# A change to a kernel

A Trainium2 kernel in raw Bass. Each change is traced through the code before it is run; then its result is given, and at the end why.

## The inputs

From the reference program:

~~~python
D_MODEL = 1024
BATCH = 1
SEQ = 256
DEPTH = 2
EPS = 1e-6
ROPE_THETA = 10000.0
D_FF = 2816
GDN_HEADS = 4
GDN_DK = 128
GDN_DV = 128
GDN_CONV = 4
GDN_CHUNK = 64
RET_HEADS = 4
RET_DK = 64
RET_DV = 128
RET_CHUNK = 64
DIL_HEADS = 4
DIL_DH = 128
DIL_PATTERNS = ((128, 1), (512, 4), (2048, 16))
DIFF_HEADS = 4
DIFF_DK = 64
DIFF_DV = 128
Q_BLOCK = 128
GDN_QK_W = GDN_HEADS * GDN_DK
GDN_V_W = GDN_HEADS * GDN_DV
GDN_CONV_W = 2 * GDN_QK_W + GDN_V_W
RET_QK_W = RET_HEADS * RET_DK
RET_V_W = RET_HEADS * RET_DV
IN0_SPLITS = (GDN_CONV_W, GDN_V_W, GDN_HEADS, GDN_HEADS, RET_QK_W, RET_QK_W, RET_V_W, RET_V_W)
IN0_W = sum(IN0_SPLITS)
MIX0_W = GDN_V_W + RET_V_W
DIL_W = DIL_HEADS * DIL_DH
DIFF_QK_W = DIFF_HEADS * 2 * DIFF_DK
DIFF_V_W = DIFF_HEADS * DIFF_DV
IN1_SPLITS = (DIL_W, DIL_W, DIL_W, DIFF_QK_W, DIFF_QK_W, DIFF_V_W)
IN1_W = sum(IN1_SPLITS)
MIX1_W = DIL_W + DIFF_V_W
N_EVEN = (DEPTH + 1) // 2
N_ODD = DEPTH // 2
MIX_WIDTH = 1024
A_GROUPS = 4
CHUNK = 128
def setup_inputs(seed=0):
    out = dict(first_inputs(seed))
    for name, value in second_inputs(seed + 1).items():
        if name != "x":
            out[name + "_2"] = value
    return out
def setup_inputs(seed=0):
    import zlib
    import numpy as np
    out = dict(_drawn_inputs(seed))
    spreads = {}
    factors = {'l1_lambda_k1': 8.271,
     'l1_lambda_k2': 7.46,
     'sgu_ln_b_2': 3.824,
     'rwkv_w2_2': 3.825,
     'nsa_cmp_pos_k_2': 8.0,
     'moe_router_b_2': 4.307,
     'l0_ffn2_norm': 2.779,
     'l1_ffn2_norm': 2.936,
     'rwkv_k_k_2': 2.763,
     'rwkv_gn_b_2': 3.156,
     'nsa_cmp_pos_v_2': 2.91,
     'l1_ffn1_norm': 4.294,
     'l1_mix_norm': 3.362,
     'l1_diff_norm': 3.317}
    for name, (base, spread) in spreads.items():
        noise = np.random.default_rng([zlib.crc32(name.encode()), seed]).standard_normal(out[name].shape)
        drawn = base * np.exp(spread * noise) if base else spread * noise
        out[name] = jnp.asarray(drawn.astype(out[name].dtype))
    for name, factor in factors.items():
        out[name] = (out[name] * factor).astype(out[name].dtype)
    return out
~~~

## The kernel

This version passes the check below. Parts that the changes do not touch are left out, as marked.

~~~python
import math
from contextlib import ExitStack
import numpy as np
import concourse.bass as bass
from concourse import mybir
F32 = mybir.dt.float32
F32R = mybir.dt.float32r
BF16 = mybir.dt.bfloat16
ACT = mybir.ActivationFunctionType
ALU = mybir.AluOpType
AX = mybir.AxisListType
P = 128
SEQ, D_MODEL, D_FF = 256, 1024, 2816
TT = SEQ // P
KT = D_MODEL // P
EXPERTS, D_EXPERT = 8, 1408
EPS = 1e-6
STEP = 3 * D_MODEL
COLS = STEP // KT
SLOTS = 3
PART = STEP // 3
# ... lines 22 to 27 left out
NETWORK = [("ffn", 0), ("delta", 1), ("ffn", 2), ("ffn", 3), ("attention", 4), ("ffn", 5), ("final", 0),
           ("rwkv", 6), ("ffn", 7), ("sparse", 8), ("moe", 9), ("final", 1)]
FF_STEPS, EXPERT_STEPS = D_FF // P, D_EXPERT // P
OUT_STEPS = -(-D_MODEL // COLS)
# ... lines 32 to 35 left out
STEPS = {"ffn": FF_STEPS, "moe": EXPERTS * EXPERT_STEPS + 1, "final": 0, "delta": DELTA_T + DELTA_K + OUT_STEPS,
# ... lines 37 to 40 left out
        self.at, self.width = {}, 0
# ... lines 42 to 60 left out
        self.marks, self.sem, self.name, self.n = marks, sem, name, 0
# ... lines 62 to 74 left out
def network_kernel(nc, x_in, stream, columns_in, rows_in, tables_in, gains_in, out, marks):
    ctx = ExitStack()
    with ctx:
        def sb(name, shape):
            return ctx.enter_context(nc.sbuf_tensor(name, shape, F32))
        def sem(name):
            return ctx.enter_context(nc.semaphore(name))
        ring = sb("ring", [P, SLOTS, STEP])
        X = sb("X", [P, TT, D_MODEL])
# ... lines 84 to 87 left out
            m_back = own.enter_context(nc.sbuf_tensor("m_back", [P, 2 * TT, SEQ], F32R))
        O = sb("O", [P, TT, D_MODEL])
# ... lines 90 to 93 left out
        rms = sb("rms", [P, TT])
        rstd = sb("rstd", [P, TT])
# ... lines 96 to 98 left out
        warm, warm_exp, warm_silu = (sb(n, [P, 1]) for n in ("warm", "warm_exp", "warm_silu"))
        psum = ctx.enter_context(nc.psum_tensor("psum", [P, 8, 512], F32))
        class Arena:
# ... lines 102 to 106 left out
            def __call__(self, name, shape, dtype=F32):
                self.taken += 4 * math.prod(shape[1:])
                return self.own.enter_context(nc.sbuf_tensor(name, shape, dtype))
# ... lines 110 to 113 left out
        with Arena() as take:
            w_hi, w_lo = (take(n, [P, 2, STEP], F32R) for n in ("w_hi", "w_lo"))
            silu, gated = (take(n, [P, 2, SEQ]) for n in ("silu", "gated"))
            act_hi, act_lo = (take(n, [P, 2, SEQ], F32R) for n in ("act_hi", "act_lo"))
            gain_row = take("gain_row", [P, D_MODEL])
# ... lines 119 to 132 left out
        eps, ln_eps, gn_eps, two_eps = (table("eps")[:, i:i + 1] for i in range(4))
# ... lines 134 to 146 left out
        ffn_gated = sem("ffn_gated")
        row_loaded = sem("gain_row_loaded")
        ffn_act_ready = sem("ffn_act_ready")
        stored = sem("out_stored")
# ... lines 151 to 157 left out
        norm, ffn, delta, attn = (stages[n] for n in ("norm", "ffn", "delta", "attention"))
        rwkv, sparse, moe, proj, inverse = (stages[n] for n in ("rwkv", "sparse", "moe", "proj", "inverse"))
        def after(label):
            name, n = marks.get(label, ("norm_tensor", 1))
            return progress[name].sem, n
# ... lines 163 to 193 left out
        first_step, total = [], 0
        for kind, _ in NETWORK:
# ... lines 196 to 250 left out
        def norm_scalar(act, n):
            if n > 0:
                act.activation(warm[:, :], eps, ACT.Sqrt)
            for t in range(TT):
                act.wait_ge(*after(f"x {n} {t}"))
                act.activation(O[:, t, :], X[:, t, :], ACT.Square, scale=D_MODEL ** -0.5,
                               accum_out=squares[:, t:t + 1]).then_inc(*norm.scalar(f"norm {n} squares {t}"))
                act.wait_ge(*after(f"norm {n} squares {t}"))
                act.activation(rms[:, t:t + 1], squares[:, t:t + 1], ACT.Sqrt, bias=eps).then_inc(*norm.scalar(f"norm {n} root {t}"))
# ... lines 260 to 313 left out
        def head_vector(dve, n, pairs=PAIRS):
            hi, lo = operand(n)
# ... lines 316 to 322 left out
        def stats_scalar(act, n):
            act.activation(warm[:, :], eps, ACT.Sqrt)
            for t in range(TT):
                act.wait_ge(*after(f"x {n} {t}"))
                act.activation(O[:, t, :], X[:, t, :], ACT.Square, scale=D_MODEL ** -0.5,
                               accum_out=squares[:, t:t + 1]).then_inc(*norm.scalar(f"norm {n} squares"))
# ... lines 329 to 349 left out
        def turn_tensor(pe, name, stage, tiles, sources, ts=range(TT), warm=(0, 0)):
# ... lines 351 to 363 left out
        def turn_vector(dve, name, stage, tiles, ts=range(TT)):
            for t, q in places(tiles, ts):
                dve.wait_ge(*after(f"{name} hi {t} {q}"))
                at, _ = turned(t, q)
# ... lines 368 to 370 left out
        def turn_scalar(act, name, stage, tiles, ts=range(TT)):
# ... lines 372 to 374 left out
        def wait_hT(eng, name, t=TT - 1, k=KT - 1):
# ... lines 376 to 390 left out
        def proj_tensor(pe, name, g0, kinds, source, tiles=KT, between={}, after_first=None, warm=0, after_tile={}, keep_last=False, begun={}):
# ... lines 392 to 442 left out
        def proj_copies_scalar(act, name, at, kinds, place, between={}, ahead=False, later={}, before={}):
# ... lines 444 to 458 left out
        def proj_copies_vector(dve, name, at, kinds, place, between={}, ahead=False, later={}, lasts=(), row_at=None, scale_of=None):
# ... lines 460 to 501 left out
        def wait_proj(eng, name, kinds, steps=range(99)):
# ... lines 503 to 506 left out
        def out_tensor(pe, name, at, tiles=KT, after_first=None, warm=0, turns=2, begun={}):
# ... lines 508 to 515 left out
        def out_scalar(act, at, name, done, stage, tiles=KT, meanwhile=None, ahead=False, turned=None):
# ... lines 517 to 543 left out
        def out_pool(pool, at, first=0):
# ... lines 545 to 550 left out
        def out_vector(dve, name, at, ahead=1):
# ... lines 552 to 578 left out
        def out_turn_vector(dve, name, at, stage, tiles=KT, meanwhile=None):
# ... lines 580 to 591 left out
        for kind, _ in NETWORK:
# ... lines 593 to 601 left out
        def ffn_tensor(pe, at):
            n, g0, f0 = STEPS[NETWORK[at][0]], first_step[at], ffn_steps_before[at]
# ... lines 604 to 637 left out
            def down(s, sv, first, last):
                g = g0 + s
                pe.wait_ge(lo_last_ready, g0 + sv + 1)
                if not last:
                    pe.wait_ge(ffn_act_ready, f0 + sv + 1)
                if first and after_mixer(at):
                    for i in range(2 * TT):
                        settle_bank(pe, i)
                if last:
                    tiles = [(t, h) for h in range(2) for t in range(TT)]
                    hi, lo = ([x[:, s % 2, t * P:(t + 1) * P] for t in range(TT)] for x in (act_hi, act_lo))
                    pe.wait_ge(ffn_gated, 2 * (f0 + sv) + 2)
                    for some in (tiles[0:2], tiles[2:4]):
                        for t, h in some:
                            for x in (w_hi, w_lo):
                                pe.matmul(psum[:, 2 * t + h, :], hi[t], x[:, g % 2, 2 * D_MODEL + h * 512:2 * D_MODEL + (h + 1) * 512],
                                          start=False, stop=False, skip_group_check=True)
                        pe.wait_ge(ffn_act_ready, f0 + sv + 1)
                        for t, h in some:
                            pe.matmul(psum[:, 2 * t + h, :], lo[t], w_hi[:, g % 2, 2 * D_MODEL + h * 512:2 * D_MODEL + (h + 1) * 512],
                                      start=False, stop=True, skip_group_check=True).then_inc(*ffn.tensor(f"ffn {at} down {t} {h}"))
                    return
                for t, h in [(t, h) for t in range(TT) for h in range(2)]:
                    c = slice(2 * D_MODEL + h * 512, 2 * D_MODEL + (h + 1) * 512)
                    ins = three_passes(pe, psum[:, 2 * t + h, :], [x[:, s % 2, t * P:(t + 1) * P] for x in (act_hi, act_lo)],
                                       [x[:, g % 2, c] for x in (w_hi, w_lo)], first, False)
                ins.then_inc(steps_used, 1)
# ... lines 665 to 683 left out
        def ffn_scalar(act, at):
            n, g0, f0 = STEPS[NETWORK[at][0]], first_step[at], ffn_steps_before[at]
# ... lines 686 to 705 left out
        def ffn_vector(dve, at, factor):
            n, g0, f0 = STEPS[NETWORK[at][0]], first_step[at], ffn_steps_before[at]
# ... lines 708 to 738 left out
        def load_gain_row(act, which):
            act.dma_start(gain_row[:, :], gains_in[which].partition_broadcast(P)).then_inc(row_loaded, 16)
# ... lines 741 to 744 left out
        def final_vector(dve, at):
            for t in range(TT):
                rstd_vector(dve, at, t)
            for t, ins in enumerate(gained(dve, at, X)):
                ins.then_inc(*norm.vector(f"x {at + 1} {t}"))
                for k in range(KT):
                    marks[f"x {at + 1} {t} {k}"] = marks[f"x {at + 1} {t}"]
# ... lines 752 to 861 left out
        def inverse_tensor(pe, name, x, warm=0, meanwhile=None, at_level={}):
# ... lines 863 to 1270 left out
        def delta_scalar(act, at):
# ... lines 1272 to 1281 left out
            def inverse_roots():
                for q in (2, 3, 0, 1):
                    act.wait_ge(*after(f"delta ss {q}"))
                    scale, bias = (float(P), two_eps) if q < 2 else (1.0, eps)
# ... lines 1286 to 1310 left out
            def token_rows(name, c, dst, factor):
# ... lines 1312 to 1314 left out
                for h in range(4):
                    does(f"used delta tok {name} {c}", dst[:, h, :], bank(f"delta tok {name} {c}")[:, h * P:(h + 1) * P], ACT.Copy,
                         scale=factor[:, h:h + 1])
# ... lines 1318 to 1342 left out
            def root(t):
                act.wait_ge(*after(f"delta o sum {t}"))
                does(f"delta o root {t}", d_rms[:, 4 * t:4 * t + 4], d_sum[:, 4 * t:4 * t + 4], ACT.Sqrt, scale=1.0 / P, bias=eps)
# ... lines 1346 to 1405 left out
        def delta_vector(dve, at):
# ... lines 1407 to 1465 left out
            def unit(q):
                dve.wait_ge(*after(f"delta root {q}"))
                qk = d_qkv[:, 2 * q:2 * q + 2, :]
                does(f"delta norm {q}", dve.tensor_tensor, qk, qk, d_square[:, 2 * q:2 * q + 2, :], ALU.mult)
# ... lines 1470 to 1647 left out
        def turn_unit_tensor(pe, stage, label, s, source, warm=0):
# ... lines 1649 to 1731 left out
        def attention_scalar(act, at):
# ... lines 1733 to 1749 left out
            def root(t):
                act.wait_ge(*after(f"attn square sum {t}"))
                does(f"attn root {t}", a_small[:, 16 + 4 * t:20 + 4 * t], a_small[:, 8 + 4 * t:12 + 4 * t], ACT.Sqrt, scale=1.0 / P, bias=eps)
# ... lines 1753 to 1764 left out
            for h in range(HEADS):
                does(f"used attn o {DILATED} 1", O[:, 1, h * P:(h + 1) * P], bank(f"attn o {DILATED} 1")[:, h * P:(h + 1) * P], ACT.Copy,
                     scale=a_max[:, h, 1:2])
# ... lines 1768 to 2287 left out
        def rwkv_tensor(pe, at):
# ... lines 2289 to 2401 left out
            def result(half, c, warm=0):
                b = open_bank(pe, f"rwkv y {half} {c}")
                keep_warm(pe, b, warm)
                pe.wait_ge(*after(f"used rwkv B {half} 1"))
                pe.wait_ge(*after(f"used rwkv sa {half} {c}"))
                for ti in range(2):
                    from_state(b, half, c, ti, r_pm, REC)
                    for _, par, hh, m, v in heads(half, c)[2 * ti:2 * ti + 2]:
                        pe.matmul(b[:, hh * 64:hh * 64 + 64], r_R[half][:, m, :], v, start=c == 0, stop=False)
                        ins = pe.matmul(b[:, hh * 64:hh * 64 + 64], r_B[half][:, m, :], r_sa[:, hh, :], start=False, stop=c == 0 or par == 1)
                ins.then_inc(*rwkv.tensor(f"rwkv y {half} {c}"))
# ... lines 2413 to 2483 left out
        def rwkv_scalar(act, at):
# ... lines 2485 to 2495 left out
            def sigmoids():
                for name, dst, bias in (("w", r_ld, "w0"), ("a", r_a, "a0")):
                    for i in range(2):
                        act.wait_ge(*after(f"rwkv {name} {i}"))
                        for j in range(2):
                            c = 2 * i + j
                            does(f"used rwkv {name} {i}", dst[:, c, :], bank(f"rwkv {name} {i}")[:, j * SEQ:(j + 1) * SEQ], ACT.Sigmoid,
                                 bias=col(bias)[:, c:c + 1])
# ... lines 2504 to 2537 left out
            def group_squares(t):
# ... lines 2539 to 2541 left out
                for g in range(4):
                    does("rwkv sgu var", r_junk[:, g * P:(g + 1) * P], r_tok[:, t, 512 + g * P:512 + (g + 1) * P], ACT.Square,
                         bias=r_gsum[:, 1, 4 * t + g:4 * t + g + 1], accum_out=r_gsum[:, 2, 4 * t + g:4 * t + g + 1])
# ... lines 2545 to 2564 left out
            def root(t, half):
                i = 8 * t + 4 * half
                act.wait_ge(*after(f"rwkv y var {t} {half}"))
                does(f"rwkv y root {t} {half}", r_stat[:, 4, i:i + 4], r_stat[:, 3, i:i + 4], ACT.Sqrt, scale=1.0 / 64, bias=gn_eps)
# ... lines 2569 to 2677 left out
        def rwkv_vector(dve, at):
# ... lines 2679 to 2718 left out
            def group_scale():
                dve.wait_ge(*after("rwkv sgu root"))
# ... lines 2721 to 2740 left out
            def exponents():
                settle()
                does(None, dve.tensor_scalar, r_mid[:, :, :], r_c.rearrange("p c (h t) -> p c h t", h=2)[:, :, :, P - 1], 0.5, None, ALU.mult)
                dve.wait_ge(*after("rwkv kn root"))
# ... lines 2745 to 2811 left out
            def result(half, c):
                dve.wait_ge(*after(f"rwkv y {half} {c}"))
                y, mean = bank(f"rwkv y {half} {c}")[:, 0:SEQ], r_stat[:, 5, 8 * c + 4 * half:8 * c + 4 * half + 4]
                does(None, dve.tensor_reduce, mean, groups(y, 64), AX.X, ALU.add)
                settle()
                does(None, dve.tensor_scalar, mean, mean, 1.0 / 64, None, ALU.mult)
                settle()
                does(f"used rwkv y {half} {c}", dve.tensor_tensor, groups(O[:, c, 512 + 256 * half:768 + 256 * half], 64), groups(y, 64), wide(mean, 64),
                     ALU.subtract)
            def turn(t, q):
                dve.wait_ge(*after(f"rwkv hi {t} {q}"))
                place, _ = turned(t, q)
# ... lines 2824 to 2882 left out
        MOE_STEPS = EXPERTS * EXPERT_STEPS
        UP_BANK, AUX_BANK, DOWN_LAG = 4, 6, 2
        CHUNKS = [(t, h) for t in range(TT) for h in range(2)]
        with Arena() as take:
# ... lines 2887 to 2892 left out
            m_gate = take("m_gate", [P, 2 * TT, 2])
# ... lines 2894 to 2899 left out
            m_router = take("m_router", [P, KT, EXPERTS])
            m_squares = take("m_squares", [P, OUT_STEPS, TT])
            m_partial = take("m_partial", [P, TT])
        with Arena() as take:
            take.beyond_split("x_filler")
            take("x_kept", [P, 8 * SEQ + D_MODEL])
            take("x_rows", [P, 2 * TT * D_MODEL])
            m_xT = take("m_xT", [P, KT, SEQ])
            m_squared = take("m_squared", [P, TT, D_MODEL])
        y_hi, y_lo = (x.rearrange("p k s -> p (k s)").rearrange("p (t d) -> p t d", t=TT) for x in (hT_hi, hT_lo))
        def out_piece(s):
            return slice(s * COLS, min((s + 1) * COLS, D_MODEL))
        def route_turn_tensor(pe, n, p, ts=range(TT)):
            b = open_bank(pe, f"moe turn {p}" if len(ts) == TT else f"moe turn {p} at {ts[0]}")
            for t in ts:
                for i in range(2):
                    k = 2 * p + i
                    pe.wait_ge(*after(f"x {n} {t} {k}"))
                    ins = pe.transpose(b[:, (i * TT + t) * P:(i * TT + t + 1) * P], X[:, t, k * P:(k + 1) * P], ident)
# ... lines 2919 to 2935 left out
        def route_scalar(act, n):
            g0 = moe_first - OUT_STEPS
            def square(s, t):
                c = out_piece(s)
                act.wait_ge(*after(f"x {n} {t} {c.stop // P - 1}"))
                act.activation(m_squared[:, t, c], X[:, t, c], ACT.Square, scale=D_MODEL ** -0.5,
                               accum_out=m_squares[:, s, t:t + 1]).then_inc(*moe.scalar(f"moe square {s} {t}"))
            def rounded(s, t):
                act.wait_ge(*after(f"moe xg {s} {t}"))
                act.activation(hn_hi[:, t, out_piece(s)], O[:, t, out_piece(s)], ACT.Copy).then_inc(*moe.scalar(f"moe hn hi {s} {t}"))
            def root(t):
                act.wait_ge(*after(f"moe square 2 {t}"))
                act.wait_ge(*after("moe partial"))
                act.activation(rms[:, t:t + 1], m_squares[:, 2, t:t + 1], ACT.Sqrt, bias=m_partial[:, t:t + 1]) \
                   .then_inc(*moe.scalar(f"moe root {t}"))
# ... lines 2951 to 2971 left out
        def route_pool(pool, n):
            g0 = moe_first - OUT_STEPS
            def scaled(s, t):
                c = out_piece(s)
                pool.wait_ge(*after(f"x {n} {t} {c.stop // P - 1}"))
                pool.tensor_tensor(O[:, t, c], X[:, t, c], gain_row[:, c], ALU.mult).then_inc(*moe.pool(f"moe xg {s} {t}"))
            def less_rounded(s, t):
                c = out_piece(s)
                pool.wait_ge(*after(f"moe hn hi {s} {t}"))
                pool.tensor_tensor(hn_lo[:, t, c], O[:, t, c], hn_hi[:, t, c].bitcast(F32), ALU.subtract).then_inc(*moe.pool(f"moe hn {s} {t}"))
            split_lo_last(pool, g0 + 1, g0 + 1)
            pool.wait_ge(row_loaded, 16 * sum(kind in ("final", "moe") for kind, _ in NETWORK[:n + 1]))
# ... lines 2984 to 2992 left out
        def router_vector(dve, n):
            dve.tensor_tensor(m_router[:, :, :], col("router").rearrange("p (k e) -> p k e", k=KT), wide(gain_of(n), EXPERTS), ALU.mult) \
               .then_inc(*moe.vector("moe router"))
        turned_ready = sem("moe_turned_ready")
        pick_ready = sem("moe_pick_ready")
        piece_ready = sem("moe_piece_ready")
        even_taken = sem("moe_even_taken")
        odd_taken = sem("moe_odd_taken")
        y_hi_ready = sem("moe_y_hi_ready")
# ... lines 3002 to 3007 stand in the diff
        def groups(tiles):
            return [(x,) for x in range(EXPERTS)] if tiles == 2 else \
                [(0,)] + [tuple(sorted(range(x, min(x + 2, EXPERTS)), key=lambda e: MOE_SET[e])) for x in range(1, EXPERTS, 2)]
        def group_of(e, tiles):
            return next(q for q, xs in enumerate(groups(tiles)) if e in xs)
# ... lines 3013 to 3019 left out
        def place_of(e, tiles):
            return 2 * (e % 2) if tiles == 2 else MOE_SET[e]
# ... lines 3022 to 3034 left out
        def gathered(x, tiles, place, k, n=1):
            return x[:, k, 0:2 * P] if tiles == 2 else x[:, k, place * P:(place + n) * P]
        def result_in(m, tiles):
            return any(what == "result" for _, what, _ in jobs(m, tiles))
        def unit(m):
            e, s = divmod(m, EXPERT_STEPS)
            first = m - s % 2
            return -(-EXPERT_STEPS // 2) * e + s // 2, [f for f in (first, first + 1) if f < EXPERT_STEPS * (e + 1)]
        def up_bank(u, j, tiles):
            return psum[:, UP_BANK + (j if tiles == 2 else u % 2), :]
        def up_products(u, n, tiles, o):
            banks = psum[:, UP_BANK:UP_BANK + 2, :] if tiles == 2 else psum[:, UP_BANK + u % 2:UP_BANK + u % 2 + 1, :]
# ... lines 3047 to 3049 left out
        def turned_unit(u, fs, tiles):
            slots = tiles * P
            b = up_bank(u, 0, tiles).rearrange("p (f c) -> p f c", f=2)
# ... lines 3053 to 3070 stand in the diff
            route_turn_tensor(pe, at, 3, (1,))
            router_tensor(pe, (4, 5, 6, 7))
            b = open_bank(pe, "moe before")
            keep_warm(pe, b, 14)
            pe.wait_ge(*after("moe chosen"))
            both, first = m_rank.rearrange("p t e -> p (t e)"), over(m_rank[:, 0, :], 2)
            pe.matmul(b[:, 0:2 * EXPERTS], table("upper"), both, start=True, stop=False, skip_group_check=True)
            pe.matmul(b[:, EXPERTS:3 * EXPERTS].rearrange("p (o e) -> p o e", o=2), ones, first, start=False, stop=False, skip_group_check=True)
# ... lines 3079 to 3085 stand in the diff
                xs, n = groups(tiles)[q], picked_blocks(q, tiles)
                if p == 0:
                    pe.wait_ge(pick_ready, 3 * max(xs) + 3)
                if p >= 2 or not first:
                    pe.wait_ge(odd_taken if p % 2 else even_taken, pieces_to(q, tiles) // 2 + p // 2)
                b, what = psum[:, AUX_BANK + p % 2, :], pieces(q, tiles)[p]
# ... lines 3092 to 3108 left out
            def chunk(e, c):
                t, h = CHUNKS[c]
                if c == 0:
                    pe.wait_ge(y_ready, 2 * tiles * e + 2 * tiles)
                if len(CHUNKS) * e + c >= 2:
                    pe.wait_ge(chunk_added, len(CHUNKS) * e + c - 1)
                terms = [(j, y) for j in range(tiles) for y in (y_hi, y_lo)]
                for n, (j, y) in enumerate(terms):
                    ins = pe.matmul(psum[:, AUX_BANK + c % 2, :], m_back[:, place_of(e, tiles) + j, t * P:(t + 1) * P], y[:, j, h * 512:(h + 1) * 512],
                                    start=n == 0, stop=n == len(terms) - 1, skip_group_check=True)
                ins.then_inc(chunk_ready, 1)
            def up(m, after_quarter=None):
# ... lines 3121 to 3131 left out
                if m == fs[0]:
                    pe.wait_ge(ffn_act_ready, f0 + u - (0 if tiles == 2 else 1))
# ... lines 3134 to 3142 left out
            def turn(m):
                u, fs = unit(m)
                pe.wait_ge(ffn_gated, 2 * (f0 + u) + 1)
# ... lines 3146 to 3150 left out
            def down(f, g, part_):
                e, s = divmod(f, EXPERT_STEPS)
                pe.wait_ge(ffn_act_ready, f0 + unit(f)[0] + 1)
                if s == 0 and e > 0:
                    pe.wait_ge(y_ready, 2 * tiles * e)
                for j in range(tiles):
                    for h in range(2):
                        c = slice(part_ * PART + h * 512, part_ * PART + (h + 1) * 512)
# ... lines 3159 to 3164 stand in the diff
            for p in range(len(pieces(0, tiles))):
                piece(0, p, True)
            for m in range(MOE_STEPS):
                fs = unit(m)[1]
                up(m, (lambda: turn(m - 1)) if tiles == 1 and m == fs[0] and m > 0 else None)
                if m < DOWN_LAG:
                    pe.nop().then_inc(steps_used, 1)
# ... lines 3172 to 3174 left out
                pe.wait_ge(ffn_up_ready, f0 + m + 1)
                pe.nop().then_inc(early_used, 1)
                for x, what, p in jobs(m, tiles):
                    if what == "piece":
                        if p < 2 and min(groups(tiles)[x]) >= 2:
                            pe.wait_ge(chunk_added, len(CHUNKS) * (min(groups(tiles)[x]) - 1) - 1 + p)
                        piece(x, p)
                    elif what == "chunk":
                        chunk(x, p)
# ... lines 3184 to 3195 stand in the diff
                act.wait_ge(late_loaded[k], 16 * n)
            act.nop().then_inc(hi_last_ready, DOWN_LAG)
            act.activation(warm_exp[:, :], eps, ACT.Exp)
# ... lines 3199 to 3208 stand in the diff
                act.wait_ge(piece_ready, pieces_to(q, tiles) + p + 1)
                b, what, n, place = psum[:, AUX_BANK, :], pieces(q, tiles)[p], picked_blocks(q, tiles), first_place(q, tiles)
                if what == "back":
                    if min(groups(tiles)[q]) >= 2:
                        act.wait_ge(chunk_ready, len(CHUNKS) * (min(groups(tiles)[q]) - 1))
                    ins = act.activation(m_back[:, place:place + n, :], b[:, 0:n * SEQ].rearrange("p (j t) -> p j t", j=n), ACT.Copy)
# ... lines 3215 to 3220 left out
            def round_act(m):
# ... lines 3222 to 3224 left out
                act.activation(act_of(act_hi, fs, tiles), turned_unit(u, fs, tiles), ACT.Copy).then_inc(ffn_gated, 1)
            def result(e):
                act.wait_ge(steps_used, moe_first + EXPERT_STEPS * (e + 1) + DOWN_LAG)
                gate_taken(e)
                for j in range(tiles):
                    for h in range(2):
                        act.activation(y_hi[:, j, h * 512:(h + 1) * 512], psum[:, 2 * j + h, :], ACT.Copy, scale=m_gate[:, place_of(e, tiles) + j, 0:1]) \
                           .then_inc(y_hi_ready, 1)
# ... lines 3233 to 3237 left out
            for m in range(MOE_STEPS):
                (u, fs), g = unit(m), moe_first + m
                if m == fs[-1]:
                    act.wait_ge(ffn_up_ready, f0 + m + 1)
                    act.wait_ge(ffn_act_ready, f0 + u - (0 if tiles == 2 else 1))
                    gate_taken(m // EXPERT_STEPS)
                    for j in range(tiles):
                        ins = act.activation(by_tile(silu, u, len(fs), tiles)[:, j, :], up_products(u, len(fs), tiles, 0)[:, j, :], ACT.Silu,
                                             scale=m_gate[:, place_of(m // EXPERT_STEPS, tiles) + j, 1:2])
# ... lines 3247 to 3249 left out
                for x, what, p in jobs(m, tiles):
                    if what == "result":
                        result(x)
                        round_act(m)
                if g + 2 < total:
                    split_hi(act, g + 2, g + 2, (1,))
                for x, what, p in jobs(m, tiles):
                    if what == "piece" and p % 2 == 0:
                        piece(x, p)
                if m == fs[-1] and not result_in(m, tiles):
# ... lines 3260 to 3266 stand in the diff
            def settle():
                dve.wait_ge(*moe.vector.so_far())
            dve.wait_ge(*after("moe turn 3 1"))
            does("moe xT 3 1", dve.tensor_copy, m_xT[:, 6:8, P:2 * P], bank("moe turn 3 at 1").rearrange("p (i c) -> p i c", i=2)[:, :, P:2 * P])
            split_lo(dve, moe_first, moe_first, (1,))
            for t in range(TT):
                dve.wait_ge(*after(f"moe root {t}"))
            does(None, dve.reciprocal, rstd[:, :], rms[:, :])
# ... lines 3275 to 3310 left out
            dve.nop().then_inc(lo_last_ready, DOWN_LAG)
            dve.wait_ge(*after("moe before"))
            b = bank("moe before")
            does(None, dve.scalar_tensor_tensor, m_rank[:, :, :], b[:, 0:TT * EXPERTS].rearrange("p (t e) -> p t e", t=TT), 1.0,
                 m_rank[:, :, :], ALU.add, ALU.mult)
            does("used moe before", dve.tensor_reduce, m_most[:, :], b[:, TT * EXPERTS:(TT + 1) * EXPERTS], AX.X, ALU.max)
            settle()
            does(None, dve.tensor_scalar, m_route[:, 0:EXPERTS, 0, :].rearrange("p e t -> p t e"), m_rank[:, :, :], -1.0, None, ALU.add)
# ... lines 3319 to 3329 stand in the diff
            dve.wait_ge(pick_ready, 3 * min(xs) + len(xs))
            for i in range(len(xs)):
                for t in range(TT):
                    dve.tensor_scalar(m_pick[:, t, i * slots:(i + 1) * slots], table("slots")[:, 0:slots], m_now[:, i, 0, t:t + 1], None, ALU.is_equal) \
                       .then_inc(pick_ready, 1)
        def experts_vector(dve, at, tiles):
            f0 = ffn_steps_before[at]
# ... lines 3337 to 3345 left out
            def result(e):
                for j in range(tiles):
                    for h in range(2):
                        dve.wait_ge(y_hi_ready, 2 * tiles * e + 2 * j + h + 1)
                        c = slice(h * 512, (h + 1) * 512)
                        dve.scalar_tensor_tensor(y_lo[:, j, c], psum[:, 2 * j + h, :], m_gate[:, place_of(e, tiles) + j, 0:1], y_hi[:, j, c].bitcast(F32),
                                                 ALU.mult, ALU.subtract).then_inc(y_ready, 1)
            def rounded(m):
                u, fs = unit(m)
                dve.wait_ge(ffn_gated, 2 * (f0 + u) + 2)
                dve.tensor_tensor(act_of(act_lo, fs, tiles), turned_unit(u, fs, tiles), act_of(act_hi, fs, tiles).bitcast(F32), ALU.subtract) \
                   .then_inc(ffn_act_ready, 1)
            def chunk(e, c):
                t, h = CHUNKS[c]
                dve.wait_ge(chunk_ready, len(CHUNKS) * e + c + 1)
                x = X[:, t, h * 512:(h + 1) * 512]
                dve.tensor_tensor(x, x, psum[:, AUX_BANK + c % 2, :], ALU.add).then_inc(chunk_added, 1)
# ... lines 3363 to 3365 left out
            for m in range(MOE_STEPS):
                (u, fs), g = unit(m), moe_first + m
                if m == fs[-1]:
                    dve.wait_ge(ffn_silu_ready, f0 + u + 1)
# ... lines 3370 to 3373 left out
                    ins.then_inc(ffn_gated, 1)
# ... lines 3375 to 3384 left out
                for x, what, p in jobs(m, tiles):
# ... lines 3386 to 3388 left out
                    elif what == "chunk":
                        chunk(x, p)
                    elif what == "piece" and p % 2:
                        piece(x, p)
                if tiles == 2 and m == fs[-1] and not result_in(m, tiles):
# ... lines 3394 to 3403 stand in the diff
                  "rwkv": {"tensor": rwkv_tensor, "scalar": rwkv_scalar, "vector": rwkv_vector, "pool": rwkv_pool},
                  "sparse": {"tensor": sparse_tensor, "scalar": sparse_scalar, "vector": sparse_vector, "pool": sparse_pool}}
        FIRST_LOADS, LOADS = 3, 3
# ... lines 3407 to 3410 left out
        first_mixer = min([at for at, (kind, _) in enumerate(NETWORK) if kind not in ("ffn", "final")], default=None)
        @block.tensor
        def _(pe):
# ... lines 3414 to 3431 left out
        def _(act):
# ... lines 3433 to 3453 left out
        def _(dve):
# ... lines 3455 to 3477 left out
        def _(pool):
            split_lo_last(pool, 0, 0)
            for at, (kind, n) in enumerate(NETWORK):
                if at == first_mixer:
                    pool.wait_ge(loaded, 16 * LOADS)
                if kind in MIXERS:
# ... lines 3484 to 3489 stand in the diff
            head_c, head_t = COLUMN.at["gain"][1], TABLE.at["ones"][1]
            sp.dma_start(columns[:, 0:head_c], columns_in[:, 0:head_c]).then_inc(first_loaded, 16)
            sp.dma_start(tables[:, 0:head_t], tables_in[:, 0:head_t]).then_inc(first_loaded, 16)
            def load_early(g, gv, before):
                k = in_ring(g, g)[0]
                if before is not None:
                    sp.wait_ge(lo_ready, 2 * (before + 1))
                sp.dma_start(ring[:, k, 0:2 * PART], stream[gv, :, 0:2 * PART]).then_inc(early_loaded[k], 16)
            def load_late(g, gv, before):
                k = in_ring(g, g)[0]
                if before is not None:
                    sp.wait_ge(lo_last_ready, before + 1)
                sp.dma_start(ring[:, k, 2 * PART:STEP], stream[gv, :, 2 * PART:STEP]).then_inc(late_loaded[k], 16)
# ... lines 3503 to 3507 left out
            sp.dma_start(columns[:, head_c:], columns_in[:, head_c:]).then_inc(loaded, 16)
            sp.dma_start(tables[:, head_t:], tables_in[:, head_t:]).then_inc(loaded, 16)
            sp.dma_start(rows[:, :], rows_in.partition_broadcast(P)).then_inc(loaded, 16)
            turns = max(moe_first // SLOTS - 1, 0)
            with sp.Fori(0, turns) as i:
# ... lines 3513 to 3515 left out
                load(g, g, g - SLOTS)
            for g in range(moe_first, total):
                load_early(g, g, g - SLOTS)
# ... lines 3519 to 3527 stand in the diff
    d = gate.shape[0]
    for j in range(0, down.shape[0], P):
        step = np.empty((P, STEP), np.float32)
        step[:, 0:d] = by_row_tile(gate[:, j:j + P]).reshape(P, -1)
        step[:, d:2 * d] = by_row_tile(up[:, j:j + P]).reshape(P, -1)
        step[:, 2 * d:] = down[j:j + P]
        yield step
def expert_steps(gate, up, down):
# ... lines 3536 to 3550 left out
    at = 0
# ... lines 3552 to 3559 left out
    for kind, n in NETWORK:
# ... lines 3561 to 3647 left out
    for half, theta, dim in ((32, 10000.0, 64), (64, 10000.0, 128), (8, 500000.0, 16)):
# ... lines 3649 to 3673 left out
    for _ in range(2):
        nc = bacc.Bacc("TRN2", target_bir_lowering=False, num_devices=1)
        args = [nc.dram_tensor(f"in_{n}", v.shape, F32, kind="ExternalInput").ap() for n, v in arrays.items()]
        out = nc.dram_tensor("result", a["x"].shape, F32, kind="ExternalOutput").ap()
# ... lines 3678 to 3680 left out
~~~

## The check

Each version is built for the chip and then run in the instruction-level simulator with its race detector on. The run must end, and the outputs must be finite and agree with the reference within bounds. A version can fail by a data race, a semaphore race, a deadlock, NaN or inf, wrong values, a read of memory that it has not written, or a refusal by the build. The simulator fills memory that was never written with NaN and refuses most reads of bytes that still belong to an earlier tile.

## Change 1, to the kernel above

~~~diff
--- before.py
+++ after.py
@@ -3002,6 +3002,20 @@
         y_ready = sem("moe_y_ready")
         chunk_ready = sem("moe_chunk_ready")
         chunk_added = sem("moe_chunk_added")
+        half_down = sem("last_half_down")
+        final_gained = sem("final_gained")
+        final_squared = sem("final_squared")
+        final_partial = sem("final_partial")
+        final_root = sem("final_root")
+        final_rstd = sem("final_rstd")
+        first_half_ready = sem("final_first_half_ready")
+        last_half_ready = sem("final_last_half_ready")
+        LAST_CHUNKS = [(t, h) for h in range(2) for t in range(TT)]
+        LAST_BANKS = (AUX_BANK, AUX_BANK + 1, UP_BANK, UP_BANK + 1)
+        ADDED_BEFORE_LAST = len(CHUNKS) * (EXPERTS - 1)
+        FINAL_ROWS = sum(kind in ("final", "moe") for kind, _ in NETWORK)
+        def half(x, t, h):
+            return x[:, t, h * 512:(h + 1) * 512]
         MOE_SET = (0, 1, 2, 1, 0, 1, 2, 0)
         PIECES_AT = {1: {4: (0,), 5: (1,), 6: (2,), 7: (3,), 8: (4,), 9: (5,)},
                      2: {4: (0, 1), 5: (2,), 6: (3,), 7: (4, 5), 8: (6,), 9: (7,), 10: (8, 9)}}
@@ -3053,18 +3067,16 @@
             return b[:, :, 0:slots] if len(fs) == 2 else b[:, fs[0] % 2:fs[0] % 2 + 1, 0:slots]
         def act_of(x, fs, tiles):
             return x[:, :, 0:tiles * P] if len(fs) == 2 else x[:, fs[0] % 2:fs[0] % 2 + 1, 0:tiles * P]
-        def by_load(eng, at, run, final):
+        def by_load(eng, at, run):
             eng.wait_ge(*after("moe most"))
             most = eng.value_load(m_most_int[0:1, 0:1], min_val=0, max_val=SEQ)
             before = {name: one.n for name, one in progress.items()}
             with eng.If(most < P + 1):
                 run(eng, at, 1)
-                final(eng, at + 1)
             for name, n in before.items():
                 progress[name].n = n
             with eng.Else():
                 run(eng, at, 2)
-                final(eng, at + 1)
         def moe_tensor(pe, at):
             route_turn_tensor(pe, at, 3, (0,))
             router_tensor(pe, (2, 3))
@@ -3079,7 +3091,7 @@
             pe.matmul(b[:, 2 * EXPERTS:3 * EXPERTS], ones, m_rank[:, 1, :], start=False, stop=True, skip_group_check=True) \
               .then_inc(*moe.tensor("moe before"))
             keep_warm(pe, bank("moe turn 3 at 0"), 9)
-            by_load(pe, at, experts_tensor, lambda pe, n: None)
+            by_load(pe, at, experts_tensor)
         def experts_tensor(pe, at, tiles):
             f0 = ffn_steps_before[at]
             def piece(q, p, first=False):
@@ -3159,6 +3171,33 @@
                         ins = three_passes(pe, psum[:, 2 * j + h, :], [x[:, f % 2, j * P:(j + 1) * P] for x in (act_hi, act_lo)],
                                            [x[:, g % 2, c] for x in (w_hi, w_lo)], s == 0, s == EXPERT_STEPS - 1)
                 ins.then_inc(steps_used, 1)
+            def last_down():
+                f, g = MOE_STEPS - 1, total - 1
+                u = unit(f)[0]
+                for h in range(2):
+                    c = slice(PART + h * 512, PART + (h + 1) * 512)
+                    for j in range(tiles):
+                        hi, lo = (x[:, f % 2, j * P:(j + 1) * P] for x in (act_hi, act_lo))
+                        if h == 0:
+                            pe.wait_ge(ffn_gated, 2 * (f0 + u) + 2)
+                        for x in (w_hi, w_lo):
+                            pe.matmul(psum[:, 2 * j + h, :], hi, x[:, g % 2, c], start=False, stop=False, skip_group_check=True)
+                        if h == 0:
+                            pe.wait_ge(ffn_act_ready, f0 + u + 1)
+                        ins = pe.matmul(psum[:, 2 * j + h, :], lo, w_hi[:, g % 2, c], start=False, stop=True, skip_group_check=True)
+                    ins.then_inc(half_down, 1)
+            def last_chunks():
+                e = EXPERTS - 1
+                pe.wait_ge(chunk_added, ADDED_BEFORE_LAST)
+                for h in range(2):
+                    for y, ready in ((y_hi, y_hi_ready), (y_lo, y_ready)):
+                        pe.wait_ge(ready, 2 * tiles * e + tiles * (h + 1))
+                        for t in range(TT):
+                            for j in range(tiles):
+                                ins = pe.matmul(psum[:, LAST_BANKS[TT * h + t], :], m_back[:, place_of(e, tiles) + j, t * P:(t + 1) * P],
+                                                half(y, j, h), start=y is y_hi and j == 0, stop=y is y_lo and j == tiles - 1, skip_group_check=True)
+                            if y is y_lo:
+                                ins.then_inc(chunk_ready, 1)
             for s in range(OUT_STEPS):
                 for t in range(TT):
                     pe.wait_ge(*after(f"moe hn {s} {t}"))
@@ -3184,12 +3223,11 @@
                 if tiles == 2 and m == fs[-1]:
                     turn(m)
             pe.wait_ge(lo_ready, 2 * total)
-            down(MOE_STEPS - 2, total - 1, 0)
             if tiles == 1:
                 turn(MOE_STEPS - 1)
-            down(MOE_STEPS - 1, total - 1, 1)
-            for c in range(len(CHUNKS)):
-                chunk(EXPERTS - 1, c)
+            down(MOE_STEPS - 2, total - 1, 0)
+            last_down()
+            last_chunks()
         def moe_scalar(act, at):
             for g in range(moe_first, moe_first + DOWN_LAG):
                 k, n = in_ring(g, g)
@@ -3199,10 +3237,8 @@
             act.wait_ge(*after("moe less max"))
             act.activation(m_logits[:, :, :], m_logits[:, :, :], ACT.Exp).then_inc(*moe.scalar("moe exp"))
             act.activation(warm_silu[:, :], eps, ACT.Silu)
-            def final(act, n):
-                load_gain_row(act, NETWORK[n][1])
-                norm_scalar(act, n)
-            by_load(act, at, experts_scalar, final)
+            load_gain_row(act, NETWORK[at + 1][1])
+            by_load(act, at, experts_scalar)
         def experts_scalar(act, at, tiles):
             f0 = ffn_steps_before[at]
             def piece(q, p):
@@ -3260,7 +3296,31 @@
                     round_act(m)
                 if g + 2 < total - 1:
                     split_hi(act, g + 2, g + 2, (2,))
-            result(EXPERTS - 1)
+            act.activation(warm[:, :], eps, ACT.Sqrt)
+            for h in range(2):
+                act.wait_ge(half_down, h + 1)
+                for j in range(tiles):
+                    act.activation(half(y_hi, j, h), psum[:, 2 * j + h, :], ACT.Copy, scale=m_gate[:, place_of(EXPERTS - 1, tiles) + j, 0:1]) \
+                       .then_inc(y_hi_ready, 1)
+            def root(t):
+                act.wait_ge(final_squared, TT + t + 1)
+                act.wait_ge(final_partial, 1)
+                act.activation(rms[:, t:t + 1], m_squares[:, 1, t:t + 1], ACT.Sqrt, bias=m_partial[:, t:t + 1]).then_inc(final_root, 1)
+            for c, (t, h) in enumerate(LAST_CHUNKS):
+                act.wait_ge(chunk_added, ADDED_BEFORE_LAST + c + 1)
+                act.activation(half(m_squared, t, h), half(X, t, h), ACT.Square, scale=D_MODEL ** -0.5,
+                               accum_out=m_squares[:, h, t:t + 1]).then_inc(final_squared, 1)
+                if h == 1:
+                    root(t)
+            for t in range(TT):
+                act.wait_ge(final_gained, t + 1)
+                act.wait_ge(final_rstd, t + 1)
+                act.activation(half(X, t, 0), half(O, t, 0), ACT.Copy, scale=rstd[:, t:t + 1]).then_inc(first_half_ready, 1)
+        def final_pool(pool):
+            pool.wait_ge(row_loaded, 16 * FINAL_ROWS)
+            for t in range(TT):
+                pool.wait_ge(chunk_added, ADDED_BEFORE_LAST + t + 1)
+                pool.tensor_tensor(half(O, t, 0), half(X, t, 0), gain_row[:, 0:512], ALU.mult).then_inc(final_gained, 1)
         def moe_vector(dve, at):
             def does(label, op, *args):
                 op(*args).then_inc(*moe.vector(label))
@@ -3319,11 +3379,7 @@
             does("moe most", dve.tensor_copy, m_most_int[:, :], m_most[:, :])
             settle()
             pick(dve, (0,), SEQ)
-            def final(dve, n):
-                for t in range(TT):
-                    dve.nop().then_inc(*ffn.vector(f"x {n} {t}"))
-                final_vector(dve, n)
-            by_load(dve, at, experts_vector, final)
+            by_load(dve, at, experts_vector)
         def pick(dve, xs, slots):
             for i, x in enumerate(xs):
                 dve.tensor_copy(m_now[:, i, 0:2, :], m_route[:, x, :, :]).then_inc(pick_ready, 1)
@@ -3394,10 +3450,25 @@
                     rounded(m)
                 if g + 2 < total:
                     split_lo(dve, g + 2, g + 2, (1,))
-            result(EXPERTS - 1)
-            for c in range(len(CHUNKS)):
-                chunk(EXPERTS - 1, c)
+            e = EXPERTS - 1
+            for h in range(2):
+                for j in range(tiles):
+                    dve.wait_ge(y_hi_ready, 2 * tiles * e + tiles * h + j + 1)
+                    dve.scalar_tensor_tensor(half(y_lo, j, h), psum[:, 2 * j + h, :], m_gate[:, place_of(e, tiles) + j, 0:1],
+                                             half(y_hi, j, h).bitcast(F32), ALU.mult, ALU.subtract).then_inc(y_ready, 1)
+            for c, (t, h) in enumerate(LAST_CHUNKS):
+                dve.wait_ge(chunk_ready, ADDED_BEFORE_LAST + c + 1)
+                dve.tensor_tensor(half(X, t, h), half(X, t, h), psum[:, LAST_BANKS[c], :], ALU.add).then_inc(chunk_added, 1)
+            dve.wait_ge(final_squared, TT)
+            dve.tensor_scalar(m_partial[:, :], m_squares[:, 0, :], eps, None, ALU.add).then_inc(final_partial, 1)
             dve.wait_ge(chunk_added, len(CHUNKS) * EXPERTS)
+            dve.wait_ge(row_loaded, 16 * FINAL_ROWS)
+            for t in range(TT):
+                dve.wait_ge(final_root, t + 1)
+                dve.reciprocal(rstd[:, t:t + 1], rms[:, t:t + 1]).then_inc(final_rstd, 1)
+                dve.wait_ge(final_rstd, t + 1)
+                dve.scalar_tensor_tensor(half(X, t, 1), half(X, t, 1), rstd[:, t:t + 1], gain_row[:, 512:1024], ALU.mult, ALU.mult) \
+                   .then_inc(last_half_ready, 1)
         MIXERS = {"delta": {"tensor": delta_tensor, "scalar": delta_scalar, "vector": delta_vector, "pool": delta_pool},
                   "attention": {"tensor": attention_tensor, "scalar": attention_scalar, "vector": attention_vector,
                                 "pool": attention_pool},
@@ -3484,6 +3555,8 @@
                     MIXERS[kind]["pool"](pool, at)
                 elif kind == "ffn":
                     ffn_pool(pool, at)
+                elif kind == "moe":
+                    final_pool(pool)
         @block.sync
         def _(sp):
             sp.dma_start(X[:, :, :], x_in.rearrange("o (t p) d -> p (o t) d", p=P)).then_inc(first_loaded, 16)
@@ -3519,9 +3592,10 @@
                 if g < total - 1:
                     load_late(g, g, g - SLOTS)
             for t in range(TT):
-                sp.wait_ge(*after(f"x {len(NETWORK)} {t}"))
-                sp.dma_start(out.rearrange("o (t p) d -> p (o t) d", p=P)[:, t, :], X[:, t, :]).then_inc(stored, 16)
-            sp.wait_ge(stored, 16 * TT)
+                for h, ready in ((1, last_half_ready), (0, first_half_ready)):
+                    sp.wait_ge(ready, t + 1)
+                    sp.dma_start(half(out.rearrange("o (t p) d -> p (o t) d", p=P), t, h), half(X, t, h)).then_inc(stored, 16)
+            sp.wait_ge(stored, 16 * TT * 2)
 def by_row_tile(w):
     return np.ascontiguousarray(w).reshape(-1, P, w.shape[-1]).transpose(1, 0, 2)
 def ffn_steps(gate, up, down):
~~~

### Trace

1. The hunks, in order.
 - 3002: eight semaphores, `LAST_CHUNKS`, `LAST_BANKS` = (6,7,4,5), `ADDED_BEFORE_LAST` = 28, `FINAL_ROWS` = 3, `half`.
 - 3053 and 3079: `by_load` loses `final`.
 - 3159: `last_down` (banks 0-3, `half_down`) and `last_chunks` (banks 6,7,4,5, reading `m_back`, `y_hi`, `y_lo`).
 - 3184: the tail calls them; `turn(MOE_STEPS - 1)` moves before `down(MOE_STEPS - 2, ...)`.
 - 3199: the `gain_row` load moves before the experts.
 - 3260: ScalarE tail with `m_squared`, `m_squares`, `rms`, X, O; new `final_pool` writes O.
 - 3319, 3394: VectorE tail by halves.
 - 3484, 3519: the pool call, and four stores.

2. PE tail order. EXPERT_STEPS = 11 and MOE_STEPS = 88. Unit 47 holds step 87 alone; unit 46 holds 85 and 86. With `tiles == 1`, is the earlier `turn(87)` blocked by the delayed `down(86)`? `turn` waits `ffn_gated >= 2*(f0+47)+1`, the VectorE product. Its silu waits `ffn_act_ready >= f0+46`, which units up to 45 supply. Nothing there needs `down(86)`. Step 87 uses act slot 87 % 2 = 1, whose last reader `down(85)` runs inside the loop at m = 87. The wait inside `round_act` is left out, but PE does not wait for step 87's `round_act` before `down(86)`. No cycle shows.

3. `last_down`. It waits `ffn_gated >= 2*(f0+47)+2` for the high part and `ffn_act_ready >= f0+48` for the low part. The weights are at `PART + h*512` in slot `g % 2`, as `down(f, g, 1)` had them. All products use `start=False` onto the open sums. For h = 0 it fills bank 0 (and 2), increments `half_down`, then writes bank 1 (and 3) while ScalarE reads 0. Banks differ, so there is no collision. The removed `steps_used` increment was awaited by `result(7)` (88 + 2), which is removed too.

4. `y_hi` and `y_lo`. ScalarE waits `half_down >= h+1`, which follows `chunk(6, 3)` on PE, and the Trainium skill's TensorE page says matmuls complete in program order; so the old `y_hi` is read out. Counts for `tiles = 1`: base 14, then 15 for h = 0 and 16 for h = 1. VectorE waits `14 + h + 1`; PE waits `14 + h + 1`. For `tiles = 2`: base 28, increments 29 to 32 in the order (h,j) = (0,0),(0,1),(1,0),(1,1), matching the waits. VectorE reads each bank after ScalarE's increment for it. `gate_taken(7)` was already called at m = 87. These agree.

5. `last_chunks` banks. Banks 6 and 7 are free at `chunk_added >= 28`, the end of `chunk(6, 3)`. Banks 4 and 5 held up products and the turned unit; `ffn_gated` and `ffn_act_ready` at their final values were awaited in `last_down`, so both readers are finished. c = 2h+t matches `LAST_CHUNKS` and the `chunk_ready` increments 29 to 32. Two open groups use two banks, so the start flags do not clear one another.

6. Squares and roots. `final_squared` goes 1, 2 (h = 0), 3 (t = 0, h = 1), 4. `root(0)` waits 3 and `final_partial`; VectorE gives that after all four adds and `final_squared >= 2`. The adds need no root, so no deadlock. Column 0 plus eps is the bias and column 1 the input: the full mean square plus eps. X half 1 is scaled after `final_root`, which follows ScalarE's reading of it. X half 0 is overwritten after `final_gained` and `final_rstd`. `m_squared` was live in routing beside `gain_row`, `m_squares` and `m_partial`, so it does not lie on them.

7. `gain_row` load moved early. Could it overwrite the moe gain while Pool reads it? Pool's `scaled` reads it and ScalarE's `rounded` waits `moe xg {s} {t}`; the calls of `rounded` stand in left-out lines but produce every `moe hn hi` that `experts_tensor` needs through `moe hn`. Whether the expert tiles in the left-out arena lines cover `gain_row` cannot be determined.

8. O in `final_pool`. The line is `pool.tensor_tensor(half(O, t, 0), half(X, t, 0), gain_row[:, 0:512], ALU.mult)`, after `chunk_added >= 28 + t + 1`. Operands are SBUF, so legal for Pool. X half 0 is ready: c = t at h = 0. Who else holds O's bytes? The allocation reads `m_back = own.enter_context(nc.sbuf_tensor("m_back", [P, 2 * TT, SEQ], F32R))`, indented inside a block of its own, and the next line outside it is `O = sb("O", [P, TT, D_MODEL])`. Leaving `own` releases `m_back`, so O is placed from the released address. `m_back` is 4 * 256 * 4 = 4096 bytes per partition; O is 8192. If `m_back` begins the released region, it covers `O[:, 0, 0:1024]`. The head of that block is left out, but the form matches a deliberate overlay: O is free once `moe hn` is split.

9. Is `m_back` still read when Pool writes? With `tiles == 1`, `place_of(7)` is `MOE_SET[7]` = 0, which is O[:, 0, 0:256]. With `tiles == 2`, it is 2 * (7 % 2) = 2, so places 2 and 3, which are O[:, 0, 512:1024].
 - `tiles == 2`: Pool writes only O[:, 0, 0:512] and O[:, 1, 0:512]; they miss places 2 and 3. No overlap with the live part.
 - `tiles == 1`: VectorE adds chunk 0 and `chunk_added` becomes 29; Pool then writes O[:, 0, 0:512]. PE has only signalled `chunk_ready` 29. Chunks 1, 2 and 3 still read `m_back[:, 0, ...]`, and no wait of Pool covers them: `row_loaded` is met long before and `chunk_added >= 29` implies only chunk 0.
 The removed code wrote O in `norm_scalar` only after the `x` marks, placed behind `chunk_added >= 32`. That ordering went with the block.

10. Which branch runs? `most < P + 1` compares the fullest expert of eight with 128, out of 256 tokens. A light load takes `tiles == 1`; the inputs' actual load is not derivable, but the narrow branch is the one built for the ordinary case.

11. Stores. Sync waits `last_half_ready` then `first_half_ready` for each t, with counts t+1 on separate semaphores; four stores of 16 give 64 = `16 * TT * 2`. These close.

12. Weighing. Counts, banks and waits of the new tail agree. The fault met first is Pool's write of O[:, 0, 0:512] against PE's reads of `m_back` place 0 for the last three chunks, unordered when each expert fits one tile. It would be reported as a data race, with damaged sums behind it. The remaining doubt is the unseen allocation lines and the branch taken. The forecast is a data race.

Verdict before the run: it fails with a data race (chance of passing: 30 in 100).

### Result

The version failed with a data race.

~~~text
RaceCondition: Single-core race (core 0)
WRITE(O) without proper synchronization with prior op READ(m_back) which is PE instruction #11303, but this WRITE is only synchronized with PE instructions through #11299.
Prior Instruction I-11493 :  PE Matmult wait:S[moe_y_ready]>=16 out=[dt.float32@psum_set+2048:[[4096, 128], [1, 512]]] in=[dt.float32r@hT_lo_set+512:[[2048, 128], [1, 512]], dt.float32r@m_back_set:[[1024, 128], [1, 128]]] start_tensor_calc=False stop_tensor_calc=True tile_size=(128, 128) tile_position=(0, 0)  update:S[moe_chunk_ready]++1
Current Instruction I-25956 :  PL TensorTensor wait:S[moe_chunk_added]>=29 out=[dt.float32@O_set:[[2048, 128], [1, 512]]] in=[dt.float32@X_set:[[2048, 128], [1, 512]], dt.float32@gain_row_set:[[1024, 128], [1, 512]]] op=AluOpType.mult  update:S[final_gained]++1
~~~

## Trying a fix

Step 9 found this. PE #11303 is the bank 4 product (`psum_set+2048`, `moe_y_ready` 16) reading `m_back` place 0; Pool's `O` write at `moe_chunk_added` 29 is ordered only through #11299. Pool needs `chunk_ready` 32, which covers every `m_back` read in either branch.

~~~diff
--- before.py
+++ after.py
@@ -3319,4 +3319,5 @@
         def final_pool(pool):
             pool.wait_ge(row_loaded, 16 * FINAL_ROWS)
+            pool.wait_ge(chunk_ready, ADDED_BEFORE_LAST + len(LAST_CHUNKS))
             for t in range(TT):
                 pool.wait_ge(chunk_added, ADDED_BEFORE_LAST + t + 1)
~~~

The 32nd `chunk_ready` increment sits on the last matmul that reads `m_back`, and PE completes matmuls in order, so both Pool writes of `O` follow every such read. PE never waits for Pool, and VectorE's adds do not either, so no cycle arises; 32 is the final count in both branches. The remaining risk is a second fault behind the first, in the tail's reuse of `m_squared` or in the stores, whose counts close on paper. Chance of passing: 86 in 100.

The patched version passed the check.

The pass confirms that, in the branch that ran, no write of `O` in `final_pool` meets a PE read of `m_back`; the patched version was not run on a chip. The wait cures the fault, giving up Pool's overlap with the last chunk products; If `m_back` starts where `O` does, as step 8 inferred from partly left-out lines, `tiles == 2` and the write at t = 1 did not need it. The forecast's "PE never waits for Pool" is false: `experts_tensor` waits `moe hn`, a Pool mark, but earlier, so no cycle follows.

## Why change 1 failed

The deciding rule is the message's: a write by one engine must be synchronized with another engine's prior reads of the same bytes, and a count shows only the work behind it. Before the change, VectorE's wait for `chunk_added` 32 stood ahead of the `x` marks that `norm_scalar` awaited. The Trainium skill's architecture page calls unsynchronized access to the same memory a real hazard, so the result on a chip could be wrong; that was not run.

The trace in hindsight. The forecast of the trace was right. Step 9 decided it, with step 8 supplying the overlay; both hold.

Step 8 inferred the addresses from the `own` block, whose head is left out; the message settles that the bytes of the `O` write and of `m_back` place 0 overlap, but not that the two tensors start at one address. Step 10 left the branch open; the wait of 16 with `m_back_set` at offset 0 shows `tiles == 1`. Steps 2 and 7 touched left-out lines; the message does not speak of them, though the patched version keeps the early gain load and the new PE order, and passed.

To carry over. When a tail is split so that a write starts after the first of several chunks, check whether its destination shares memory with an operand that the later chunks still read, and which wait covers the last read.
